# A change to a kernel

A Trainium2 kernel in raw Bass for eight cores. Each change is traced through the code before it is run; then its result is given, and at the end why.

## The inputs

From the reference program:

~~~python
D_MODEL = 1024
BATCH = 8
SEQ = 2048
DEPTH = 2
DEC_BATCH = 128
DEC_SEQ = 1
PAST_LEN = 16384
N_META = 16
POOL_WIDTH = D_MODEL // 2
POOL_WINDOWS = (2, 4, 8, 16)
POOL_GROUPS = len(POOL_WINDOWS)
POOL_GROUP_IN = POOL_WIDTH // POOL_GROUPS
POOL_GROUP_OUT = D_MODEL // POOL_GROUPS
POOL_HIST = max(POOL_WINDOWS) - 1
SSM_WIDTH = D_MODEL // 2
SSM_GROUP_CH = 16
SSM_GROUPS = SSM_WIDTH // SSM_GROUP_CH
SSM_STATE = 64
D_FF = 2816
CONV_W = 3
RMS_EPS = 1e-6
DT_MIN = 1e-3
DT_MAX = 1e-1
IN_COLS = POOL_WIDTH + SSM_WIDTH + 2 * D_MODEL
def setup_inputs(seed: int = 0) -> dict:
    key = jax.random.key(seed)
    ks = jax.random.split(key, 32)
    f32 = jnp.float32
    nrm = lambda k, shape, s: jax.random.normal(k, shape, f32) * s
    n_idx = jnp.arange(SSM_STATE, dtype=f32)
    return {
        "x_prompt": nrm(ks[0], (BATCH, SEQ, D_MODEL), 1.0),
        "x_sample": nrm(ks[1], (DEC_BATCH, DEC_SEQ, D_MODEL), 1.0),
        "state_pool": nrm(ks[2], (DEPTH, DEC_BATCH, POOL_HIST, POOL_WIDTH), 1.0),
        "state_ssm_re": nrm(ks[3], (DEPTH, DEC_BATCH, SSM_GROUPS, SSM_STATE), 0.5),
        "state_ssm_im": nrm(ks[4], (DEPTH, DEC_BATCH, SSM_GROUPS, SSM_STATE), 0.5),
        "state_conv": nrm(ks[5], (DEPTH, DEC_BATCH, CONV_W - 1, D_FF), 1.0),
        "meta_tokens": nrm(ks[6], (N_META, D_MODEL), 1.0),
        "norm1_g": 1.0 + nrm(ks[7], (DEPTH, D_MODEL), 0.01),
        "w_in": nrm(ks[8], (DEPTH, D_MODEL, IN_COLS), D_MODEL ** -0.5),
        "pool_w": nrm(ks[9], (DEPTH, POOL_GROUPS, POOL_GROUP_IN, POOL_GROUP_OUT), POOL_GROUP_IN ** -0.5),
        "pool_scale": 1.0 + nrm(ks[10], (DEPTH, D_MODEL), 0.1),
        "ssm_A_re": -0.5 + nrm(ks[11], (DEPTH, SSM_GROUPS, SSM_STATE), 0.01),
        "ssm_A_im": math.pi * n_idx + nrm(ks[12], (DEPTH, SSM_GROUPS, SSM_STATE), 0.01),
        "ssm_log_dt": jax.random.uniform(ks[13], (DEPTH, SSM_GROUPS), f32,
                                         math.log(DT_MIN), math.log(DT_MAX)),
        "ssm_B_re": nrm(ks[14], (DEPTH, SSM_GROUPS, SSM_STATE, SSM_GROUP_CH), SSM_GROUP_CH ** -0.5),
        "ssm_B_im": nrm(ks[15], (DEPTH, SSM_GROUPS, SSM_STATE, SSM_GROUP_CH), SSM_GROUP_CH ** -0.5),
        "ssm_C_re": nrm(ks[16], (DEPTH, SSM_GROUPS, SSM_GROUP_CH, SSM_STATE), SSM_STATE ** -0.5),
        "ssm_C_im": nrm(ks[17], (DEPTH, SSM_GROUPS, SSM_GROUP_CH, SSM_STATE), SSM_STATE ** -0.5),
        "ssm_D": nrm(ks[18], (DEPTH, SSM_WIDTH), 1.0),
        "w_glu": nrm(ks[19], (DEPTH, SSM_WIDTH, 2 * D_MODEL), SSM_WIDTH ** -0.5),
        "w_out": nrm(ks[20], (DEPTH, D_MODEL, D_MODEL), D_MODEL ** -0.5),
        "norm2_g": 1.0 + nrm(ks[21], (DEPTH, D_MODEL), 0.01),
        "w_up": nrm(ks[22], (DEPTH, D_MODEL, 2 * D_FF), D_MODEL ** -0.5),
        "conv_w": nrm(ks[23], (DEPTH, CONV_W, D_FF), CONV_W ** -0.5),
        "conv_b": nrm(ks[24], (DEPTH, D_FF), 0.02),
        "w_down": nrm(ks[25], (DEPTH, D_FF, D_MODEL), D_FF ** -0.5),
        "norm_f_g": 1.0 + nrm(ks[26], (D_MODEL,), 0.01),
    }
~~~

## The kernel

This version passes the check below. Parts that the changes do not touch are left out, as marked.

~~~python
import numpy as np
from contextlib import ExitStack
import concourse.bass as bass
import concourse.mybir as mybir
from concourse.bass_utils import run_bass_kernel_spmd
F32 = mybir.dt.float32
BF16 = mybir.dt.bfloat16
I32 = mybir.dt.int32
ALU = mybir.AluOpType
AF = mybir.ActivationFunctionType
AX = mybir.AxisListType
NCORES = 8
D = 1024
KT = 8
L = 2
DFF = 2816
FT = 22
NMETA = 16
SEQ = 2048
NPR = NMETA + SEQ
NSM = 16
NTOK = NPR + NSM
NBLK = 3
NU = NBLK * L
CH = 86
TBP = CH * 8
TWO_PI = float(2.0 * np.pi)
NK = 19
KLIST = [0, 1, 2, 3, 4, 5, 6, 7, 8, -8, -7, 7, 6, 5, 4, 3, 2, 1, 0]
V_N1, V_N2, V_NF, V_PSC, V_SSD, V_CW, V_CB, V_END = 0, 16, 32, 40, 56, 64, 196, 240
NTM = TBP + NSM
CB = CH + NSM
WT = 4 + 8 + 4 + FT
class Alloc:
    def __init__(self, nc):
        self.nc = nc
        self.base = (nc.sbuf_base + 63) // 64 * 64
        self.top = nc.sbuf_top
        self.cur = self.base
        self.off = {}
    def size(self, shape, dt):
        n = 1
        for s in shape[1:]:
            n *= s
        return (n * (2 if dt == BF16 else 4) + 63) // 64 * 64
    def new(self, name, shape, dt=F32):
        self.off[name] = self.cur
        self.cur += self.size(shape, dt)
        assert self.cur <= self.top, ("SBUF overflow", name, self.cur, self.top)
        return self.nc.alloc_sbuf_tensor_at(name, shape, dt, offset=self.off[name])
    def at(self, name, shape, dt, off):
        end = off + self.size(shape, dt)
        assert end <= self.top, ("SBUF overflow", name, end, self.top)
        self.off[name] = off
        return self.nc.alloc_sbuf_tensor_at(name, shape, dt, offset=off), end
def halves(nt):
    h = nt // 2
    return [(0, h), (h, nt - h)]
def tokens(b):
    return TBP + (NSM if b == NBLK - 1 else 0)
def build_program():
    nc = bass.Bass("TRN2", target_bir_lowering=False)
    def dram_in(n, s):
        return nc.dram_tensor(n, list(s), F32, kind="ExternalInput").ap()
    def dram_out(n, s):
        return nc.dram_tensor(n, list(s), F32, kind="ExternalOutput").ap()
# ... lines 67 to 93 left out
    o_cp = dram_out("o_cp", [128, L, FT, 2])
    o_csn = dram_out("o_csn", [128, L, FT, 16])
    o_csh = dram_out("o_csh", [L, 16, 1, DFF])
    scr1 = nc.dram_tensor("scr1", [512, 8, 102], BF16, kind="Internal").ap()
    scr2 = nc.dram_tensor("scr2", [512, 8, 102], BF16, kind="Internal").ap()
    A = Alloc(nc)
    xT = A.new("xT", [128, KT, NTM])
    hT = A.new("hT", [128, KT, NTM], BF16)
    rstd = A.new("rstd", [128, NTM])
    vecs = A.new("vecs", [128, V_END])
    ident = A.new("ident", [128, 128])
# ... lines 105 to 115 left out
    hinit = A.new("hinit", [128, 2, 16])
    tini = A.new("tini", [128, 2, 16])
    uhist = A.new("uhist", [128, L, 4, 16])
    ghist = A.new("ghist", [128, L, FT, 2])
    fpad = A.new("fpad", [128, 1])
    wW = [A.new("wW%d" % i, [128, KT, 256], BF16) for i in range(3)]
    zone = A.cur
# ... lines 123 to 132 left out
    Hp = A.new("Hp", [128, 2, 2, 16, CB], BF16)
# ... lines 134 to 152 left out
    mg, o_ = A.at("mg", [128, KT, NTM], BF16, A.off["usT"])
    assert o_ <= A.off["Gt"]
    a_ff, cur = A.at("a_ff", [128, FT, NTM], BF16, zone)
    gS, cbf, gcb, vS, wD = [], [], [], [], []
    for part, name, cols in ((gS, "gS", 2 + NTM), (cbf, "cb", NTM), (gcb, "gc", NTM), (vS, "vS", NTM)):
        for i in range(2):
            t, cur = A.at(name + str(i), [128, cols], F32, cur)
            part.append(t)
    for i in range(2):
        t, cur = A.at("wD%d" % i, [128, FT, 128], BF16, cur)
        wD.append(t)
    stcs, cur = A.at("stcs", [128, FT, 16, 2], F32, cur)
    yT, _ = A.at("yT", [128, KT, NTM], F32, zone)
    sA, sB, sC = [], [], []
    cur = zone
    for l in range(L):
        t, cur = A.at("sA%d" % l, [128, 3, 16], F32, cur)
        sA.append(t)
        t, cur = A.at("sB%d" % l, [128, 2, 16, 16], F32, cur)
        sB.append(t)
        t, cur = A.at("sC%d" % l, [128, 2, 16, 16], F32, cur)
        sC.append(t)
    kk, cur = A.at("kk", [128, 16, NK], F32, cur)
    cc, cur = A.at("cc", [128, 16, CH], F32, cur)
    t16 = []
    for i in range(12):
        t, cur = A.at("t16_%d" % i, [128, 16], F32, cur)
# ... lines 180 to 182 left out
        t, cur = A.at("pk%d" % i, [128, 16, NK], F32, cur)
        pk.append(t)
    pki, cur = A.at("pki", [128, 16, NK], I32, cur)
    PWr, cur = A.at("PWr", [128, 16, NK], F32, cur)
    PWi, cur = A.at("PWi", [128, 16, NK], F32, cur)
    bbr, cur = A.at("bbr", [128, 16, 16], F32, cur)
    bbi, cur = A.at("bbi", [128, 16, 16], F32, cur)
    BTr, cur = A.at("BTr", [128, 16, 128], F32, cur)
    BTi, cur = A.at("BTi", [128, 16, 128], F32, cur)
    Ccr, cur = A.at("Ccr", [128, 16, 128], F32, cur)
    Cci, cur = A.at("Cci", [128, 16, 128], F32, cur)
    RCr, cur = A.at("RCr", [128, 16, 128], F32, cur)
    RCn = Ccr
    Z1, cur = A.at("Z1", [128, 16, 128], F32, cur)
    Z2, cur = A.at("Z2", [128, 16, 128], F32, cur)
# ... lines 198 to 204 left out
    banks = [nc.alloc_psum_tensor("pb%d" % i, [128, 512], F32) for i in range(8)]
    def V(c0):
        return vecs[:, c0:c0 + 1]
    es = ExitStack()
    def sem(n):
        return es.enter_context(nc.semaphore(n))
# ... lines 211 to 214 left out
    s_out = sem("out_stored")
    s_ohs = sem("hs_new_stored")
    s_psn = sem("usn_stored")
    s_csn = [sem("g_sample_stored%d" % i) for i in range(2)]
    s_y = [sem("y_stored%d" % i) for i in range(2)]
    s_w = [sem("wW_landed%d" % i) for i in range(3)]
    s_wg = [sem("wG_landed%d" % i) for i in range(2)]
# ... lines 222 to 230 left out
    s_init = sem("dve_init")
    s_dc = sem("dve_chain")
# ... lines 233 to 244 left out
    s_hT = sem("dve_hT")
# ... lines 246 to 266 left out
    s_po = sem("pe_out")
    s_xo = sem("dve_x_out")
    s_pg = sem("pe_up")
    s_gh = sem("dve_ghist_in")
    s_g = sem("act_g_out")
    s_v = sem("act_v_out")
    s_cb = sem("act_cb")
    s_cc = sem("dve_conv")
    s_gc = sem("act_gelu")
    s_af = sem("dve_aff")
# ... lines 277 to 281 left out
    def phase_mix(u):
        return 1 + 2 * u + u // L
    def phase_ffn(u):
        return phase_mix(u) + 1
    def phase_fin(b):
        return phase_ffn(L * b + L - 1) + 1
    def w_done(i):
        u, k = divmod(i, WT)
        if k < 4:
            return s_pu, 16 * u + 4 * (k + 1)
        if k < 12:
            return s_pm, 80 * u + 10 * (k - 3)
        if k < 16:
            return s_po, 16 * u + 4 * (k - 11)
        return s_pg, 4 * FT * u + 4 * (k - 15)
# ... lines 297 to 302 left out
    def norm_r(b, l, second):
        return 5 * b + 2 * l + second
    def sp_program(e):
# ... lines 306 to 317 left out
        n_out = 0
# ... lines 319 to 325 left out
        for b in range(NBLK):
            last = b == NBLK - 1
            cb = CB if last else CH
            for l in range(L):
                u = L * b + l
                for t in range(4):
# ... lines 332 to 337 left out
                    for s in range(8):
                        e.dma_start(out=U8[16 * s:16 * s + 16, 8 * t:8 * t + 8, 0:cb],
                                    in_=v1[:, 8 * t:8 * t + 8, s, 0:cb]).then_inc(s_u8[t], 16)
                if last:
                    e.wait_ge(s_up, 8 * (u + 1))
                    e.dma_start(out=hsT[:], in_=stp_d[:, l]).then_inc(s_hst, 16)
                    e.wait_ge(s_hpe, 2 * (l + 1))
                    e.dma_start(out=o_hp[:, l], in_=Hend[:, l]).then_inc(s_out, 16)
                    n_out += 16
                    e.dma_start(out=h0s[:], in_=sth_d[:, l]).then_inc(s_h0, 16)
                    e.wait_ge(s_hsn, l + 1)
                    e.dma_start(out=o_hs[:, l], in_=hs_new[:]).then_inc(s_ohs, 16)
                    for g in range(4):
                        e.wait_ge(s_uh, 4 * l + g + 1)
                        e.dma_start(out=o_pp[:, l, g, :], in_=uhist[:, l, g, 1:16]).then_inc(s_out, 16)
                        n_out += 16
                    for g in range(4):
# ... lines 355 to 357 left out
                for j in range(8):
                    e.dma_start(out=v2[:, :, j, 0:cb], in_=Y8[16 * j:16 * j + 16, :, 0:cb]).then_inc(s_scr2, 16)
                e.wait_ge(s_scr2, 128 * (u + 1))
                for t in range(4):
                    e.dma_start(out=ysT[:, t, :, 0:cb], in_=scr2[t * 128:(t + 1) * 128, :, 0:cb]).then_inc(s_ysl[t], 16)
                if last:
                    e.wait_ge(s_fence, phase_mix(u) + 1)
                    e.dma_start(out=stcs[:], in_=stc_d[:, l]).then_inc(s_stc, 16)
                    for j in range(FT):
                        e.wait_ge(s_cc, FT * u + j + 1)
                        e.wait_ge(s_g, 2 * (FT * u + j + 1))
                        e.dma_start(out=o_csn[:, l, j, :], in_=gS[j % 2][:, 2 + TBP:2 + TBP + NSM]).then_inc(s_csn[j % 2], 16)
                        e.dma_start(out=o_cp[:, l, j, :], in_=ghist[:, l, j, :]).then_inc(s_out, 16)
                        n_out += 16
            if not last:
                nt2 = tokens(b + 1)
                for m in range(KT):
# ... lines 375 to 378 left out
                    e.dma_start(out=xT[:, m, 0:nt2],
                                in_=x_tT[m * 128:(m + 1) * 128, (b + 1) * TBP:(b + 1) * TBP + nt2]).then_inc(s_x, 16)
            nt = tokens(b)
            for m in range(KT):
                e.wait_ge(s_yf, 8 * b + m + 1)
                e.dma_start(out=y_allT[m * 128:(m + 1) * 128, b * TBP:b * TBP + nt], in_=ysg[m % 2][:, 0:nt]).then_inc(s_y[m % 2], 16)
        e.wait_ge(s_out, n_out)
        e.wait_ge(s_ohs, 16 * L)
        e.wait_ge(s_psn, 64 * L)
        for i in range(2):
            e.wait_ge(s_csn[i], 16 * L * FT // 2)
        e.wait_ge(s_y[0], 64 * NBLK)
        e.wait_ge(s_y[1], 64 * NBLK)
    def pool_program(e):
        def load_w(i):
            u, k = divmod(i, WT)
            l = u % L
            if i >= 3:
                e.wait_ge(*w_done(i - 3))
            t, s = wW[i % 3], s_w[i % 3]
            vin = w_in[l].rearrange("(kt p) c -> p kt c", p=128)
            if k < 4:
                c0 = (2, 3, 0, 1)[k] * 256
                e.dma_start(out=t[:], in_=vin[:, :, c0:c0 + 256]).then_inc(s, 16)
            elif k < 12:
                m = k - 4
                e.dma_start(out=t[:, :, 0:128], in_=vin[:, :, 1024 + m * 128:1152 + m * 128]).then_inc(s, 16)
                e.dma_start(out=t[:, :, 128:256], in_=vin[:, :, 2048 + m * 128:2176 + m * 128]).then_inc(s, 16)
            elif k < 16:
                m = 2 * (k - 12)
                e.dma_start(out=t[:], in_=w_out[l].rearrange("(kt p) c -> p kt c", p=128)[:, :, m * 128:m * 128 + 256]).then_inc(s, 16)
            else:
                j = k - 16
                vup = w_up[l].rearrange("(kt p) c -> p kt c", p=128)
                e.dma_start(out=t[:, :, 0:128], in_=vup[:, :, j * 128:(j + 1) * 128]).then_inc(s, 16)
                e.dma_start(out=t[:, :, 128:256], in_=vup[:, :, DFF + j * 128:DFF + (j + 1) * 128]).then_inc(s, 16)
        def load_g(u, m):
            if m >= 2:
                e.wait_ge(s_pm, 80 * u + 10 * (m - 1))
            v = w_glu[u % L].rearrange("(kt p) c -> p kt c", p=128)
            e.dma_start(out=wG[m % 2][:, :, 0:128], in_=v[:, :, m * 128:(m + 1) * 128]).then_inc(s_wg[m % 2], 16)
            e.dma_start(out=wG[m % 2][:, :, 128:256], in_=v[:, :, 1024 + m * 128:1152 + m * 128]).then_inc(s_wg[m % 2], 16)
        def load_d(u, m):
            if m >= 2:
                e.wait_ge(s_pd, 16 * u + 2 * (m - 1))
            v = w_down[u % L].rearrange("(kt p) c -> p kt c", p=128)
            e.dma_start(out=wD[m % 2][:], in_=v[:, :, m * 128:(m + 1) * 128]).then_inc(s_wd[m % 2], 16)
        for i in range(3):
            load_w(i)
        for u in range(NU):
            i0 = u * WT
            e.wait_ge(s_fence, phase_mix(u))
            e.dma_start(out=wP[:], in_=pool_w[u % L].rearrange("g p c -> p g c")).then_inc(s_wp, 16)
            load_g(u, 0)
            load_g(u, 1)
            for k in range(WT):
                if k == 16:
                    e.wait_ge(s_fence, phase_ffn(u))
                    load_d(u, 0)
                    load_d(u, 1)
                if i0 + k + 3 < NU * WT:
                    load_w(i0 + k + 3)
                if 4 <= k < 10:
                    load_g(u, k - 2)
            for m in range(2, 8):
                load_d(u, m)
    def pe_program(e):
        freed = [None] * 8
        at = [0]
        def bank(s, n):
            i = at[0] % 8
            at[0] += 1
            if freed[i] is not None:
                e.wait_ge(*freed[i])
            freed[i] = (s, n)
            return banks[i]
# ... lines 455 to 473 left out
        def stats(r, hv):
            for hi, (c0, n) in enumerate(hv):
                pt = bank(s_rt, 2 * r + hi + 1)
                e.wait_ge(s_sqa, 12 * r + 6 * hi + 6)
                e.wait_ge(s_sqd, 4 * r + 2 * hi + 2)
                for m in range(KT):
                    ins = e.matmul(pt[:, 0:n], lhsT=ones[:], rhs=sq[:, m, c0:c0 + n], start=m == 0, stop=m == KT - 1)
                ins.then_inc(s_pst, 1)
        for b in range(NBLK):
# ... lines 483 to 485 left out
            for l in range(L):
# ... lines 487 to 489 left out
                for cg in range(4):
# ... lines 491 to 493 left out
                    for ci in range(2):
                        for hi, (c0, n) in enumerate(hv):
                            z = 4 * (cg % 2) + 2 * ci + hi
                            pt = bank(s_us if cg < 2 else s_up, 8 * u + z + 1)
                            for k in range(KT):
                                if cg == 0 and ci == 0:
                                    e.wait_ge(s_hT, 16 * q1 + 8 * hi + k + 1)
                                ins = e.matmul(pt[:, 0:n], lhsT=wt[:, k, ci * 128:(ci + 1) * 128], rhs=hT[:, k, c0:c0 + n],
                                               start=k == 0, stop=k == KT - 1)
                            ins.then_inc(s_pu, 1)
                for q in range(8):
# ... lines 505 to 528 left out
                for m in range(KT):
# ... lines 530 to 533 left out
                    for hi, (c0, n) in enumerate(hv):
                        z = 16 * u + 2 * m + hi
                        sl = slice(c0, c0 + n)
                        p_gp = bank(s_sg, 3 * z + 1)
                        for k in range(KT):
                            ins = e.matmul(p_gp[:, 0:n], lhsT=wt[:, k, 0:128], rhs=hT[:, k, sl], start=k == 0, stop=k == KT - 1)
                        ins.then_inc(s_pm, 1)
                        p_gs = bank(s_sg, 3 * z + 2)
                        for k in range(KT):
                            ins = e.matmul(p_gs[:, 0:n], lhsT=wt[:, k, 128:256], rhs=hT[:, k, sl], start=k == 0, stop=k == KT - 1)
                        ins.then_inc(s_pm, 1)
                        p_yp = bank(s_mz, 2 * z + 1)
                        e.wait_ge(s_dT, 4 * u + m // 2 + 1)
# ... lines 547 to 569 left out
                for j in range(FT):
                    i = u * WT + 16 + j
                    wt = wW[i % 3]
                    e.wait_ge(s_w[i % 3], w_landed[i])
                    for hi, (c0, n) in enumerate(hv):
                        z = 2 * (FT * u + j) + hi
                        p_g = bank(s_g, z + 1)
                        for k in range(KT):
                            if j == 0:
                                e.wait_ge(s_hT, 16 * q2 + 8 * hi + k + 1)
                            ins = e.matmul(p_g[:, 0:n], lhsT=wt[:, k, 0:128], rhs=hT[:, k, c0:c0 + n], start=k == 0, stop=k == KT - 1)
                        ins.then_inc(s_pg, 1)
                        p_v = bank(s_v, z + 1)
                        for k in range(KT):
                            ins = e.matmul(p_v[:, 0:n], lhsT=wt[:, k, 128:256], rhs=hT[:, k, c0:c0 + n], start=k == 0, stop=k == KT - 1)
                        ins.then_inc(s_pg, 1)
                for m in range(KT):
                    wt = wD[m % 2]
                    e.wait_ge(s_wd[m % 2], 64 * u + 16 * (m // 2 + 1))
                    for hi, (c0, n) in enumerate(hv):
                        pt = bank(s_xd, 16 * u + 2 * m + hi + 1)
                        for k in range(FT):
                            if m == 0 and hi == 0 and k in (0, FT - 2):
                                e.wait_ge(s_af, FT * u + (FT - 2 if k == 0 else FT))
                            ins = e.matmul(pt[:, 0:n], lhsT=wt[:, k, :], rhs=a_ff[:, k, c0:c0 + n], start=k == 0, stop=k == FT - 1)
                        ins.then_inc(s_pd, 1)
            stats(5 * b + 4, hv)
    def act_program(e):
        for l in range(L):
            d0, a0 = 7 * l, 10 * l
            e.wait_ge(s_setl[l], 48)
            e.activation(out=t16[0][:], in_=sA[l][:, 2, :], func=AF.Exp).then_inc(s_sa, 1)
            e.wait_ge(s_sd, d0 + 1)
            e.activation(out=pk[0][:], in_=pk[0][:], func=AF.Exp).then_inc(s_sa, 1)
            e.wait_ge(s_sd, d0 + 2)
            e.activation(out=pk[3][:], in_=pk[2][:], func=AF.Sin, scale=TWO_PI).then_inc(s_sa, 1)
            e.wait_ge(s_sd, d0 + 3)
            e.activation(out=pk[4][:], in_=pk[5][:], func=AF.Sin, scale=TWO_PI).then_inc(s_sa, 1)
            e.wait_ge(s_sd, d0 + 4)
            e.activation(out=Ei[l][:], in_=Ei[l][:], func=AF.Sin, scale=TWO_PI).then_inc(s_sa, 1)
            e.wait_ge(s_sd, d0 + 5)
            e.activation(out=Er[l][:], in_=Er[l][:], func=AF.Sin, scale=TWO_PI).then_inc(s_sa, 1)
            e.wait_ge(s_sd, d0 + 6)
            e.copy(out=Cout[l][:, :, 0, :], in_=Ccr[:]).then_inc(s_sa, 1)
            e.wait_ge(s_sd, d0 + 7)
            e.copy(out=RCbr[0:64, :, 0, :], in_=RCr[0:64])
            e.copy(out=RCbr[64:128, :, 1, :], in_=RCr[64:128]).then_inc(s_sa, 1)
            e.copy(out=BTrb[:], in_=BTr[:]).then_inc(s_sa, 1)
            e.copy(out=BTib[:], in_=BTi[:]).then_inc(s_sa, 1)
            for ri in range(2):
                for q in range(4):
# ... lines 621 to 624 left out
        at = [16 * L]
        def bank(n=1):
            i = at[0] % 8
            at[0] += n
            return banks[i]
        def squares(r, hv, src):
            if r >= 1:
                e.wait_ge(s_pst, 2 * r)
            for hi, (c0, n) in enumerate(hv):
                for m in range(KT):
                    if m % 4 != 3:
                        e.activation(out=sq[:, m, c0:c0 + n], in_=src[:, m, c0:c0 + n], func=AF.Square).then_inc(s_sqa, 1)
        def roots(r, hv):
            for hi, (c0, n) in enumerate(hv):
                e.wait_ge(s_pst, 2 * r + hi + 1)
                e.activation(out=rt[:, c0:c0 + n], in_=bank()[:, 0:n], func=AF.Sqrt, scale=1.0 / D, bias=epsb[:]).then_inc(s_rt, 1)
        for b in range(NBLK):
# ... lines 642 to 645 left out
            for l in range(L):
# ... lines 647 to 672 left out
                for q in range(8):
                    pt = bank()
                    e.wait_ge(s_pt, 8 * u + q + 1)
                    if q == 0:
                        e.wait_ge(s_hp, 2 * u + 2)
                    e.copy(out=Y8[:, 4 * q:4 * q + 4, 0:cb], in_=pt[:].rearrange("p (g c) -> p g c", g=4)[:, :, 0:cb]).then_inc(s_y8, 1)
                for t in range(4):
                    e.wait_ge(s_yst, 4 * u + t + 1)
# ... lines 681 to 687 left out
                for m in range(KT):
                    for hi, (c0, n) in enumerate(hv):
# ... lines 690 to 693 left out
                        e.wait_ge(s_pm, 5 * z + 1)
                        e.activation(out=sg[hi][:, 0, 0:n], in_=p_gp[:, 0:n], func=AF.Sigmoid).then_inc(s_sg, 1)
                        e.wait_ge(s_pm, 5 * z + 2)
                        e.activation(out=sg[hi][:, 1, 0:n], in_=p_gs[:, 0:n], func=AF.Sigmoid).then_inc(s_sg, 1)
                        e.wait_ge(s_pm, 5 * z + 5)
                        e.activation(out=sg[hi][:, 2, 0:n], in_=p_z2[:, 0:n], func=AF.Sigmoid).then_inc(s_sg, 1)
                bank(16)
                e.wait_ge(s_fence, phase_ffn(u))
                squares(norm_r(b, l, 1), hv, xT)
                roots(norm_r(b, l, 1), hv)
                for j in range(FT):
                    f = FT * u + j
                    gs_, vs_, cb_, gc_ = gS[j % 2], vS[j % 2], cbf[j % 2], gcb[j % 2]
                    if j >= 2:
                        e.wait_ge(s_cc, f - 1)
                        e.wait_ge(s_af, f - 1)
                        if last:
                            e.wait_ge(s_csn[j % 2], 16 * (l * FT // 2 + j // 2))
                    for hi, (c0, n) in enumerate(hv):
                        z = 2 * f + hi
                        p_g, p_v = bank(), bank()
                        e.wait_ge(s_pg, 2 * z + 1)
                        e.copy(out=gs_[:, 2 + c0:2 + c0 + n], in_=p_g[:, 0:n]).then_inc(s_g, 1)
                        e.wait_ge(s_pg, 2 * z + 2)
                        e.copy(out=vs_[:, c0:c0 + n], in_=p_v[:, 0:n]).then_inc(s_v, 1)
                    e.wait_ge(s_gh, f + 1)
                    e.wait_ge(s_g, 2 * f + 2)
                    e.activation(out=cb_[:, 0:TBP], in_=gs_[:, 0:TBP], func=AF.Identity,
                                 scale=V(V_CW + l * 3 * FT + j), bias=V(V_CB + l * FT + j)).then_inc(s_cb, 1)
                    e.wait_ge(s_cc, f + 1)
                    e.activation(out=gc_[:, 0:nt], in_=cb_[:, 0:nt], func=AF.Gelu_apprx_tanh).then_inc(s_gc, 1)
                bank(16)
            e.wait_ge(s_fence, phase_fin(b))
            for m in range(1, KT, 2):
                e.copy(out=yT[:, m, 0:nt], in_=xT[:, m, 0:nt]).then_inc(s_ya, 1)
            r = 5 * b + 4
            e.wait_ge(s_pst, 2 * r)
# ... lines 731 to 734 left out
    def dve_program(e):
        chain = [0]
        def tick():
            chain[0] += 1
            return chain[0]
        def tt(out, a, c, op):
            return e.tensor_tensor(out=out, in0=a, in1=c, op=op)
        e.memset(ones[:], 1.0).then_inc(s_init, 1)
        e.memset(epsb[:], 1e-6).then_inc(s_init, 1)
        e.memset(Hend[:], 0.0).then_inc(s_init, 1)
        e.memset(uhist[:], 0.0).then_inc(s_init, 1)
        e.memset(ghist[:], 0.0).then_inc(s_init, 1)
        e.memset(hinit[:], 0.0).then_inc(s_init, 1)
        e.wait_ge(s_const, 64)
        e.wait_ge(s_kc, 32)
        for l in range(L):
# ... lines 751 to 753 left out
            def bc(t):
                return t[:].unsqueeze(2).to_broadcast([128, 16, NK])
            e.wait_ge(s_setl[l], 48)
            e.tensor_scalar(out=lid[:], in0=sA[l][:, 1, :], scalar1=1.0 / TWO_PI, scalar2=None, op0=ALU.mult).then_inc(s_dc, 1)
            n_lid = tick()
            e.wait_ge(s_sa, a0 + 1)
# ... lines 760 to 773 left out
            tt(pk[2][:], pk[1][:], pk[2][:], ALU.subtract).then_inc(s_sd, 1)
            e.tensor_scalar(out=pk[4][:], in0=pk[1][:], scalar1=0.25, scalar2=None, op0=ALU.add).then_inc(s_dc, 1)
            e.wait_ge(s_dc, tick())
            e.tensor_copy(out=pki[:], in_=pk[4][:]).then_inc(s_dc, 1)
# ... lines 778 to 839 left out
            def b16(t):
                return t[:].unsqueeze(2).to_broadcast([128, 16, 16])
# ... lines 842 to 855 left out
            def v4(t):
                return t[:].rearrange("p g (k q) -> p g k q", k=8)
            def vb(ap):
                return ap.unsqueeze(2).to_broadcast([128, 16, 8, 16])
            def pb_(ap):
                return ap.unsqueeze(3).to_broadcast([128, 16, 8, 16])
            def cmul(outr, outi, vr, vi, pr, pi):
                tt(v4(Z1), vb(vr), pb_(pr), ALU.mult).then_inc(s_dc, 1)
                tick()
                tt(v4(Z2), vb(vi), pb_(pi), ALU.mult).then_inc(s_dc, 1)
                e.wait_ge(s_dc, tick())
                tt(outr[:], Z1[:], Z2[:], ALU.subtract).then_inc(s_dc, 1)
                e.wait_ge(s_dc, tick())
                tt(v4(Z1), vb(vr), pb_(pi), ALU.mult).then_inc(s_dc, 1)
                tick()
                tt(v4(Z2), vb(vi), pb_(pr), ALU.mult).then_inc(s_dc, 1)
                e.wait_ge(s_dc, tick())
# ... lines 873 to 911 left out
        at = [16 * L]
        def bank(n=1):
            i = at[0] % 8
            at[0] += n
            return banks[i]
        def squares(r, hv, src):
            for hi, (c0, n) in enumerate(hv):
                for m in range(3, KT, 4):
                    tt(sq[:, m, c0:c0 + n], src[:, m, c0:c0 + n], src[:, m, c0:c0 + n], ALU.mult).then_inc(s_sqd, 1)
        def recips(r, hi, c0, n):
            e.wait_ge(s_rt, 2 * r + hi + 1)
            e.reciprocal(out=rstd[:, c0:c0 + n], in_=rt[:, c0:c0 + n]).then_inc(s_dc, 1)
            return tick()
        def norm(r, gcol, hv):
            squares(r, hv, xT)
            bank(2)
            for hi, (c0, n) in enumerate(hv):
                e.wait_ge(s_dc, recips(r, hi, c0, n))
                for m in range(KT):
                    e.scalar_tensor_tensor(out=hT[:, m, c0:c0 + n], in0=xT[:, m, c0:c0 + n], scalar=V(gcol + m),
                                           in1=rstd[:, c0:c0 + n], op0=ALU.mult, op1=ALU.mult).then_inc(s_hT, 1)
        for b in range(NBLK):
            last = b == NBLK - 1
# ... lines 935 to 937 left out
            for l in range(L):
# ... lines 939 to 947 left out
                for g in range(4):
                    for hi, (c0, n) in enumerate(hv):
                        pt = bank()
                        e.wait_ge(s_pu, 16 * u + 8 + 2 * g + hi + 1)
                        e.tensor_copy(out=upT[:, g, 16 + c0:16 + c0 + n], in_=pt[:, 0:n]).then_inc(s_up, 1)
                R8, e1r, e1i = sm[:, 0, :], sm[:, 1, :], sm[:, 2, :]
                Hr, Hi_ = Hend[:, l, 0, :], Hend[:, l, 1, :]
# ... lines 955 to 1033 left out
                    def bb(ap):
                        return ap.unsqueeze(2).to_broadcast([128, 16, 16])
# ... lines 1036 to 1105 left out
                for m in range(KT):
                    for hi, (c0, n) in enumerate(hv):
# ... lines 1108 to 1121 left out
                        e.wait_ge(s_dc, tick())
                        tt(mg[:, m, c0:c0 + n], g0, g2, ALU.add).then_inc(s_mg, 1)
                for m in range(KT):
                    for hi, (c0, n) in enumerate(hv):
                        pt = bank()
                        z = 16 * u + 2 * m + hi + 1
                        e.wait_ge(s_po, z)
                        tt(xT[:, m, c0:c0 + n], xT[:, m, c0:c0 + n], pt[:, 0:n], ALU.add).then_inc(s_xo, 1)
                if last:
                    e.wait_ge(s_ohs, 16 * (l + 1))
                    e.wait_ge(s_psn, 64 * (l + 1))
                e.wait_ge(s_xo, 16 * (u + 1))
                e.memset(fpad[:], 0.0).then_inc(s_fence, 1)
                norm(norm_r(b, l, 1), V_N2 + l * 8, hv)
                bank(4 * FT)
                if last:
                    e.wait_ge(s_stc, 16 * (l + 1))
                for j in range(FT):
                    f = FT * u + j
                    gs_, vs_, cb_, gc_ = gS[j % 2], vS[j % 2], cbf[j % 2], gcb[j % 2]
                    cw = [V(V_CW + (l * 3 + k) * FT + j) for k in range(3)]
                    bias = V(V_CB + l * FT + j)
                    if u >= L or j >= 2:
                        e.wait_ge(s_cc, f if j < 2 else f - 1)
                    e.tensor_copy(out=gs_[:, 0:2], in_=ghist[:, l, j, :]).then_inc(s_gh, 1)
                    e.wait_ge(s_gh, f + 1)
                    e.wait_ge(s_g, 2 * f + 2)
                    e.wait_ge(s_cb, f + 1)
                    e.scalar_tensor_tensor(out=cb_[:, 0:TBP], in0=gs_[:, 1:1 + TBP], scalar=cw[1], in1=cb_[:, 0:TBP],
                                           op0=ALU.mult, op1=ALU.add).then_inc(s_dc, 1)
                    e.wait_ge(s_dc, tick())
                    e.scalar_tensor_tensor(out=cb_[:, 0:TBP], in0=gs_[:, 2:2 + TBP], scalar=cw[2], in1=cb_[:, 0:TBP],
                                           op0=ALU.mult, op1=ALU.add)
                    if last:
                        cs = cb_[:, TBP:TBP + NSM]
                        e.tensor_scalar(out=cs, in0=stcs[:, j, :, 0], scalar1=cw[0], scalar2=bias, op0=ALU.mult, op1=ALU.add).then_inc(s_dc, 1)
                        e.wait_ge(s_dc, tick())
                        e.scalar_tensor_tensor(out=cs, in0=stcs[:, j, :, 1], scalar=cw[1], in1=cs, op0=ALU.mult, op1=ALU.add).then_inc(s_dc, 1)
                        e.wait_ge(s_dc, tick())
                        e.scalar_tensor_tensor(out=cs, in0=gs_[:, 2 + TBP:2 + TBP + NSM], scalar=cw[2], in1=cs, op0=ALU.mult, op1=ALU.add)
                    e.tensor_copy(out=ghist[:, l, j, :], in_=gs_[:, TBP:TBP + 2]).then_inc(s_cc, 1)
                    e.wait_ge(s_gc, f + 1)
                    e.wait_ge(s_v, 2 * f + 2)
                    tt(a_ff[:, j, 0:nt], gc_[:, 0:nt], vs_[:, 0:nt], ALU.mult).then_inc(s_af, 1)
                for m in range(KT):
                    for hi, (c0, n) in enumerate(hv):
                        pt = bank()
                        z = 16 * u + 2 * m + hi + 1
                        e.wait_ge(s_pd, z)
                        tt(xT[:, m, c0:c0 + n], xT[:, m, c0:c0 + n], pt[:, 0:n], ALU.add).then_inc(s_xd, 1)
                if last:
                    e.wait_ge(s_csn[0], 8 * (l + 1) * FT)
                    e.wait_ge(s_csn[1], 8 * (l + 1) * FT)
                e.wait_ge(s_xd, 16 * (u + 1))
                e.memset(fpad[:], 0.0).then_inc(s_fence, 1)
            for m in range(0, KT, 2):
                e.tensor_copy(out=yT[:, m, 0:nt], in_=xT[:, m, 0:nt]).then_inc(s_yd, 1)
            r = 5 * b + 4
            e.wait_ge(s_ya, 4 * b + 4)
# ... lines 1181 to 1205 left out
    def fm(v, ntile):
        v = np.asarray(v, f32)
        lead = v.shape[:-1]
        return np.ascontiguousarray(np.moveaxis(v.reshape(lead + (ntile, 128)), -1, 0))
# ... lines 1210 to 1218 left out
    def gl(a):
        a = np.asarray(a, f32)
        rest = a.shape[3:]
        a = a.reshape((L, 16, 2, 64) + rest)
        a = np.moveaxis(a, (2, 3), (0, 1))
        return np.ascontiguousarray(a.reshape((128, L, 16) + rest))
# ... lines 1225 to 1240 left out
_PROG = None
# ... lines 1242 to 1286 left out
def kernel(**inp):
    global _PROG
    f32 = np.float32
    if _PROG is None:
        _PROG = build_program()
# ... lines 1292 to 1294 left out
    P = [assemble_core(r) for r in res.results]
# ... lines 1296 to 1303 left out
~~~

## The check

Each version is built for the chip and then run in the instruction-level simulator with its race detector on. The run must end, and the outputs must be finite and agree with the reference within bounds. A version can fail by a data race, a semaphore race, a deadlock, NaN or inf, wrong values, a read of memory that it has not written, or a refusal by the build. The simulator fills memory that was never written with NaN and refuses most reads of bytes that still belong to an earlier tile. The race detector takes semaphore waits and drains, with what follows from them, as order. Queue order serves between TensorE's matmuls and transposes, except in the row-tile case below; on another engine it does not order a compute instruction's write after an earlier compute instruction's read, whatever the distance. It also counts as data races, when nothing orders them, two engines on one PSUM bank and 32-partition quadrant, reads included; two matmuls from different row tiles of one tiling mode into one bank and quadrant; and two Pool instructions in which different Q7 cores both read or both write the same 16 partitions, the cores being counted from each operand's start partition. A wait on an engine's compute instruction covers its earlier compute instructions. Most reads of SBUF or PSUM bytes last written under another tensor's name are refused, padding included.

## Change 1, to the kernel above

~~~diff
--- before.py
+++ after.py
@@ -98,7 +98,8 @@
     scr2 = nc.dram_tensor("scr2", [512, 8, 102], BF16, kind="Internal").ap()
     A = Alloc(nc)
     xT = A.new("xT", [128, KT, NTM])
-    hT = A.new("hT", [128, KT, NTM], BF16)
+    hT = A.new("hT", [128, KT, 2 + NTM], BF16)
+    htail = A.new("htail", [128, L, KT, 2], BF16)
     rstd = A.new("rstd", [128, NTM])
     vecs = A.new("vecs", [128, V_END])
     ident = A.new("ident", [128, 128])
@@ -116,7 +117,6 @@
     hinit = A.new("hinit", [128, 2, 16])
     tini = A.new("tini", [128, 2, 16])
     uhist = A.new("uhist", [128, L, 4, 16])
-    ghist = A.new("ghist", [128, L, FT, 2])
     fpad = A.new("fpad", [128, 1])
     wW = [A.new("wW%d" % i, [128, KT, 256], BF16) for i in range(3)]
     zone = A.cur
@@ -153,11 +153,15 @@
     mg, o_ = A.at("mg", [128, KT, NTM], BF16, A.off["usT"])
     assert o_ <= A.off["Gt"]
     a_ff, cur = A.at("a_ff", [128, FT, NTM], BF16, zone)
-    gS, cbf, gcb, vS, wD = [], [], [], [], []
-    for part, name, cols in ((gS, "gS", 2 + NTM), (cbf, "cb", NTM), (gcb, "gc", NTM), (vS, "vS", NTM)):
-        for i in range(2):
-            t, cur = A.at(name + str(i), [128, cols], F32, cur)
-            part.append(t)
+    cbf, gcb, wD = [], [], []
+    for i in range(4):
+        t, cur = A.at("cb%d" % i, [128, NTM // 2], F32, cur)
+        cbf.append(t)
+    for i in range(4):
+        t, cur = A.at("gc%d" % i, [128, NTM // 2], F32, cur)
+        gcb.append(t)
+    gsn, cur = A.at("gsn", [128, FT, 2 + NSM], F32, cur)
+    cur = max(cur, A.off["Hp"])
     for i in range(2):
         t, cur = A.at("wD%d" % i, [128, FT, 128], BF16, cur)
         wD.append(t)
@@ -215,7 +219,7 @@
     s_out = sem("out_stored")
     s_ohs = sem("hs_new_stored")
     s_psn = sem("usn_stored")
-    s_csn = [sem("g_sample_stored%d" % i) for i in range(2)]
+    s_csn = sem("gsn_stored")
     s_y = [sem("y_stored%d" % i) for i in range(2)]
     s_w = [sem("wW_landed%d" % i) for i in range(3)]
     s_wg = [sem("wG_landed%d" % i) for i in range(2)]
@@ -267,9 +271,8 @@
     s_po = sem("pe_out")
     s_xo = sem("dve_x_out")
     s_pg = sem("pe_up")
-    s_gh = sem("dve_ghist_in")
-    s_g = sem("act_g_out")
-    s_v = sem("act_v_out")
+    s_hh = sem("dve_h_halo")
+    s_g = sem("act_gsn")
     s_cb = sem("act_cb")
     s_cc = sem("dve_conv")
     s_gc = sem("act_gelu")
@@ -363,12 +366,9 @@
                 if last:
                     e.wait_ge(s_fence, phase_mix(u) + 1)
                     e.dma_start(out=stcs[:], in_=stc_d[:, l]).then_inc(s_stc, 16)
-                    for j in range(FT):
-                        e.wait_ge(s_cc, FT * u + j + 1)
-                        e.wait_ge(s_g, 2 * (FT * u + j + 1))
-                        e.dma_start(out=o_csn[:, l, j, :], in_=gS[j % 2][:, 2 + TBP:2 + TBP + NSM]).then_inc(s_csn[j % 2], 16)
-                        e.dma_start(out=o_cp[:, l, j, :], in_=ghist[:, l, j, :]).then_inc(s_out, 16)
-                        n_out += 16
+                    e.wait_ge(s_g, FT * (l + 1))
+                    e.dma_start(out=o_csn[:, l], in_=gsn[:, :, 2:2 + NSM]).then_inc(s_csn, 16)
+                    e.dma_start(out=o_cp[:, l], in_=gsn[:, :, 0:2]).then_inc(s_csn, 16)
             if not last:
                 nt2 = tokens(b + 1)
                 for m in range(KT):
@@ -385,8 +385,7 @@
         e.wait_ge(s_out, n_out)
         e.wait_ge(s_ohs, 16 * L)
         e.wait_ge(s_psn, 64 * L)
-        for i in range(2):
-            e.wait_ge(s_csn[i], 16 * L * FT // 2)
+        e.wait_ge(s_csn, 32 * L)
         e.wait_ge(s_y[0], 64 * NBLK)
         e.wait_ge(s_y[1], 64 * NBLK)
     def pool_program(e):
@@ -498,7 +497,7 @@
                             for k in range(KT):
                                 if cg == 0 and ci == 0:
                                     e.wait_ge(s_hT, 16 * q1 + 8 * hi + k + 1)
-                                ins = e.matmul(pt[:, 0:n], lhsT=wt[:, k, ci * 128:(ci + 1) * 128], rhs=hT[:, k, c0:c0 + n],
+                                ins = e.matmul(pt[:, 0:n], lhsT=wt[:, k, ci * 128:(ci + 1) * 128], rhs=hT[:, k, 2 + c0:2 + c0 + n],
                                                start=k == 0, stop=k == KT - 1)
                             ins.then_inc(s_pu, 1)
                 for q in range(8):
@@ -534,13 +533,14 @@
                     for hi, (c0, n) in enumerate(hv):
                         z = 16 * u + 2 * m + hi
                         sl = slice(c0, c0 + n)
+                        hsl = slice(2 + c0, 2 + c0 + n)
                         p_gp = bank(s_sg, 3 * z + 1)
                         for k in range(KT):
-                            ins = e.matmul(p_gp[:, 0:n], lhsT=wt[:, k, 0:128], rhs=hT[:, k, sl], start=k == 0, stop=k == KT - 1)
+                            ins = e.matmul(p_gp[:, 0:n], lhsT=wt[:, k, 0:128], rhs=hT[:, k, hsl], start=k == 0, stop=k == KT - 1)
                         ins.then_inc(s_pm, 1)
                         p_gs = bank(s_sg, 3 * z + 2)
                         for k in range(KT):
-                            ins = e.matmul(p_gs[:, 0:n], lhsT=wt[:, k, 128:256], rhs=hT[:, k, sl], start=k == 0, stop=k == KT - 1)
+                            ins = e.matmul(p_gs[:, 0:n], lhsT=wt[:, k, 128:256], rhs=hT[:, k, hsl], start=k == 0, stop=k == KT - 1)
                         ins.then_inc(s_pm, 1)
                         p_yp = bank(s_mz, 2 * z + 1)
                         e.wait_ge(s_dT, 4 * u + m // 2 + 1)
@@ -573,15 +573,17 @@
                     e.wait_ge(s_w[i % 3], w_landed[i])
                     for hi, (c0, n) in enumerate(hv):
                         z = 2 * (FT * u + j) + hi
-                        p_g = bank(s_g, z + 1)
+                        p_g = bank(s_cc, z + 1)
                         for k in range(KT):
                             if j == 0:
                                 e.wait_ge(s_hT, 16 * q2 + 8 * hi + k + 1)
-                            ins = e.matmul(p_g[:, 0:n], lhsT=wt[:, k, 0:128], rhs=hT[:, k, c0:c0 + n], start=k == 0, stop=k == KT - 1)
+                            if j == 0 and k == 0 and hi == 0:
+                                e.wait_ge(s_hh, 2 * u + 1)
+                            ins = e.matmul(p_g[:, 0:2 + n], lhsT=wt[:, k, 0:128], rhs=hT[:, k, c0:c0 + 2 + n], start=k == 0, stop=k == KT - 1)
                         ins.then_inc(s_pg, 1)
-                        p_v = bank(s_v, z + 1)
+                        p_v = bank(s_af, z + 1)
                         for k in range(KT):
-                            ins = e.matmul(p_v[:, 0:n], lhsT=wt[:, k, 128:256], rhs=hT[:, k, c0:c0 + n], start=k == 0, stop=k == KT - 1)
+                            ins = e.matmul(p_v[:, 0:n], lhsT=wt[:, k, 128:256], rhs=hT[:, k, 2 + c0:2 + c0 + n], start=k == 0, stop=k == KT - 1)
                         ins.then_inc(s_pg, 1)
                 for m in range(KT):
                     wt = wD[m % 2]
@@ -590,7 +592,7 @@
                         pt = bank(s_xd, 16 * u + 2 * m + hi + 1)
                         for k in range(FT):
                             if m == 0 and hi == 0 and k in (0, FT - 2):
-                                e.wait_ge(s_af, FT * u + (FT - 2 if k == 0 else FT))
+                                e.wait_ge(s_af, 2 * FT * u + 2 * (FT - 2 if k == 0 else FT))
                             ins = e.matmul(pt[:, 0:n], lhsT=wt[:, k, :], rhs=a_ff[:, k, c0:c0 + n], start=k == 0, stop=k == FT - 1)
                         ins.then_inc(s_pd, 1)
             stats(5 * b + 4, hv)
@@ -701,27 +703,28 @@
                 e.wait_ge(s_fence, phase_ffn(u))
                 squares(norm_r(b, l, 1), hv, xT)
                 roots(norm_r(b, l, 1), hv)
+                def gelu(f, n):
+                    e.wait_ge(s_cc, f + 1)
+                    if f >= 4:
+                        e.wait_ge(s_af, f - 3)
+                    e.activation(out=gcb[f % 4][:, 0:n], in_=cbf[f % 4][:, 0:n], func=AF.Gelu_apprx_tanh).then_inc(s_gc, 1)
                 for j in range(FT):
-                    f = FT * u + j
-                    gs_, vs_, cb_, gc_ = gS[j % 2], vS[j % 2], cbf[j % 2], gcb[j % 2]
-                    if j >= 2:
-                        e.wait_ge(s_cc, f - 1)
-                        e.wait_ge(s_af, f - 1)
-                        if last:
-                            e.wait_ge(s_csn[j % 2], 16 * (l * FT // 2 + j // 2))
                     for hi, (c0, n) in enumerate(hv):
-                        z = 2 * f + hi
-                        p_g, p_v = bank(), bank()
-                        e.wait_ge(s_pg, 2 * z + 1)
-                        e.copy(out=gs_[:, 2 + c0:2 + c0 + n], in_=p_g[:, 0:n]).then_inc(s_g, 1)
-                        e.wait_ge(s_pg, 2 * z + 2)
-                        e.copy(out=vs_[:, c0:c0 + n], in_=p_v[:, 0:n]).then_inc(s_v, 1)
-                    e.wait_ge(s_gh, f + 1)
-                    e.wait_ge(s_g, 2 * f + 2)
-                    e.activation(out=cb_[:, 0:TBP], in_=gs_[:, 0:TBP], func=AF.Identity,
-                                 scale=V(V_CW + l * 3 * FT + j), bias=V(V_CB + l * FT + j)).then_inc(s_cb, 1)
-                    e.wait_ge(s_cc, f + 1)
-                    e.activation(out=gc_[:, 0:nt], in_=cb_[:, 0:nt], func=AF.Gelu_apprx_tanh).then_inc(s_gc, 1)
+                        f = 2 * (FT * u + j) + hi
+                        npr = n - NSM if (last and hi == 1) else n
+                        p_g = bank(2)
+                        e.wait_ge(s_pg, 2 * f + 1)
+                        if f >= 4:
+                            e.wait_ge(s_gc, f - 3)
+                        e.activation(out=cbf[f % 4][:, 0:npr], in_=p_g[:, 0:npr], func=AF.Identity,
+                                     scale=V(V_CW + l * 3 * FT + j), bias=V(V_CB + l * FT + j)).then_inc(s_cb, 1)
+                        if npr < n:
+                            if j == 0 and l > 0:
+                                e.wait_ge(s_csn, 32 * l)
+                            e.copy(out=gsn[:, j, :], in_=p_g[:, npr:n + 2]).then_inc(s_g, 1)
+                        if f > 2 * FT * u:
+                            gelu(f - 1, hv[(f - 1) % 2][1])
+                gelu(2 * FT * (u + 1) - 1, hv[1][1])
                 bank(16)
             e.wait_ge(s_fence, phase_fin(b))
             for m in range(1, KT, 2):
@@ -743,7 +746,7 @@
         e.memset(epsb[:], 1e-6).then_inc(s_init, 1)
         e.memset(Hend[:], 0.0).then_inc(s_init, 1)
         e.memset(uhist[:], 0.0).then_inc(s_init, 1)
-        e.memset(ghist[:], 0.0).then_inc(s_init, 1)
+        e.memset(htail[:], 0.0).then_inc(s_init, 1)
         e.memset(hinit[:], 0.0).then_inc(s_init, 1)
         e.wait_ge(s_const, 64)
         e.wait_ge(s_kc, 32)
@@ -928,7 +931,7 @@
             for hi, (c0, n) in enumerate(hv):
                 e.wait_ge(s_dc, recips(r, hi, c0, n))
                 for m in range(KT):
-                    e.scalar_tensor_tensor(out=hT[:, m, c0:c0 + n], in0=xT[:, m, c0:c0 + n], scalar=V(gcol + m),
+                    e.scalar_tensor_tensor(out=hT[:, m, 2 + c0:2 + c0 + n], in0=xT[:, m, c0:c0 + n], scalar=V(gcol + m),
                                            in1=rstd[:, c0:c0 + n], op0=ALU.mult, op1=ALU.mult).then_inc(s_hT, 1)
         for b in range(NBLK):
             last = b == NBLK - 1
@@ -1133,36 +1136,47 @@
                 e.wait_ge(s_xo, 16 * (u + 1))
                 e.memset(fpad[:], 0.0).then_inc(s_fence, 1)
                 norm(norm_r(b, l, 1), V_N2 + l * 8, hv)
-                bank(4 * FT)
+                e.tensor_copy(out=hT[:, :, 0:2], in_=htail[:, l]).then_inc(s_hh, 1)
+                e.wait_ge(s_hh, 2 * u + 1)
+                e.wait_ge(s_hT, 32 * u + 32)
+                e.tensor_copy(out=htail[:, l], in_=hT[:, :, TBP:TBP + 2]).then_inc(s_hh, 1)
                 if last:
                     e.wait_ge(s_stc, 16 * (l + 1))
+                def product(f, p_v):
+                    j = f // 2 - FT * u
+                    c0, n = hv[f % 2]
+                    e.wait_ge(s_gc, f + 1)
+                    e.wait_ge(s_pg, 2 * f + 2)
+                    tt(a_ff[:, j, c0:c0 + n], gcb[f % 4][:, 0:n], p_v[:, 0:n], ALU.mult).then_inc(s_af, 1)
+                before = None
                 for j in range(FT):
-                    f = FT * u + j
-                    gs_, vs_, cb_, gc_ = gS[j % 2], vS[j % 2], cbf[j % 2], gcb[j % 2]
-                    cw = [V(V_CW + (l * 3 + k) * FT + j) for k in range(3)]
-                    bias = V(V_CB + l * FT + j)
-                    if u >= L or j >= 2:
-                        e.wait_ge(s_cc, f if j < 2 else f - 1)
-                    e.tensor_copy(out=gs_[:, 0:2], in_=ghist[:, l, j, :]).then_inc(s_gh, 1)
-                    e.wait_ge(s_gh, f + 1)
-                    e.wait_ge(s_g, 2 * f + 2)
-                    e.wait_ge(s_cb, f + 1)
-                    e.scalar_tensor_tensor(out=cb_[:, 0:TBP], in0=gs_[:, 1:1 + TBP], scalar=cw[1], in1=cb_[:, 0:TBP],
-                                           op0=ALU.mult, op1=ALU.add).then_inc(s_dc, 1)
-                    e.wait_ge(s_dc, tick())
-                    e.scalar_tensor_tensor(out=cb_[:, 0:TBP], in0=gs_[:, 2:2 + TBP], scalar=cw[2], in1=cb_[:, 0:TBP],
-                                           op0=ALU.mult, op1=ALU.add)
-                    if last:
-                        cs = cb_[:, TBP:TBP + NSM]
-                        e.tensor_scalar(out=cs, in0=stcs[:, j, :, 0], scalar1=cw[0], scalar2=bias, op0=ALU.mult, op1=ALU.add).then_inc(s_dc, 1)
+                    for hi, (c0, n) in enumerate(hv):
+                        f = 2 * (FT * u + j) + hi
+                        npr = n - NSM if (last and hi == 1) else n
+                        p_g, p_v = bank(), bank()
+                        cb_ = cbf[f % 4]
+                        cw = [V(V_CW + (l * 3 + k) * FT + j) for k in range(3)]
+                        if npr < n:
+                            cs = cb_[:, npr:n]
+                            e.tensor_scalar(out=cs, in0=stcs[:, j, :, 0], scalar1=cw[0], scalar2=V(V_CB + l * FT + j),
+                                            op0=ALU.mult, op1=ALU.add).then_inc(s_dc, 1)
+                            e.wait_ge(s_dc, tick())
+                            e.scalar_tensor_tensor(out=cs, in0=stcs[:, j, :, 1], scalar=cw[1], in1=cs, op0=ALU.mult, op1=ALU.add).then_inc(s_dc, 1)
+                            tick()
+                        e.wait_ge(s_cb, f + 1)
+                        if npr < n:
+                            e.wait_ge(s_g, FT * l + j + 1)
+                        e.scalar_tensor_tensor(out=cb_[:, 0:npr], in0=p_g[:, 1:1 + npr], scalar=cw[1], in1=cb_[:, 0:npr],
+                                               op0=ALU.mult, op1=ALU.add).then_inc(s_dc, 1)
                         e.wait_ge(s_dc, tick())
-                        e.scalar_tensor_tensor(out=cs, in0=stcs[:, j, :, 1], scalar=cw[1], in1=cs, op0=ALU.mult, op1=ALU.add).then_inc(s_dc, 1)
-                        e.wait_ge(s_dc, tick())
-                        e.scalar_tensor_tensor(out=cs, in0=gs_[:, 2 + TBP:2 + TBP + NSM], scalar=cw[2], in1=cs, op0=ALU.mult, op1=ALU.add)
-                    e.tensor_copy(out=ghist[:, l, j, :], in_=gs_[:, TBP:TBP + 2]).then_inc(s_cc, 1)
-                    e.wait_ge(s_gc, f + 1)
-                    e.wait_ge(s_v, 2 * f + 2)
-                    tt(a_ff[:, j, 0:nt], gc_[:, 0:nt], vs_[:, 0:nt], ALU.mult).then_inc(s_af, 1)
+                        if npr < n:
+                            e.scalar_tensor_tensor(out=cs, in0=p_g[:, 2 + npr:2 + n], scalar=cw[2], in1=cs, op0=ALU.mult, op1=ALU.add)
+                        e.scalar_tensor_tensor(out=cb_[:, 0:npr], in0=p_g[:, 2:2 + npr], scalar=cw[2], in1=cb_[:, 0:npr],
+                                               op0=ALU.mult, op1=ALU.add).then_inc(s_cc, 1)
+                        if before is not None:
+                            product(*before)
+                        before = (f, p_v)
+                product(*before)
                 for m in range(KT):
                     for hi, (c0, n) in enumerate(hv):
                         pt = bank()
@@ -1170,8 +1184,7 @@
                         e.wait_ge(s_pd, z)
                         tt(xT[:, m, c0:c0 + n], xT[:, m, c0:c0 + n], pt[:, 0:n], ALU.add).then_inc(s_xd, 1)
                 if last:
-                    e.wait_ge(s_csn[0], 8 * (l + 1) * FT)
-                    e.wait_ge(s_csn[1], 8 * (l + 1) * FT)
+                    e.wait_ge(s_csn, 32 * (l + 1))
                 e.wait_ge(s_xd, 16 * (u + 1))
                 e.memset(fpad[:], 0.0).then_inc(s_fence, 1)
             for m in range(0, KT, 2):
~~~

### Trace

1. The hunks in order.
 - `hT` gains two leading columns. `htail` [128, L, KT, 2] BF16 is new and `ghist` goes.
 - `gS` and `vS` go. `cbf` and `gcb` become four half-width buffers each, and `gsn` is new. `wD` starts at `max(cur, A.off["Hp"])`.
 - `s_csn` becomes one semaphore, `s_hh` is new, `s_gh` and `s_v` go, and `s_g` is redefined.
 - SP stores `gsn` with two DMAs per layer, and its final wait becomes `32 * L`.
 - PE reads `hT` shifted by 2. `p_g` is 2+n wide, freed by `s_cc`; `p_v` is freed by `s_af`; the down waits double.
 - ACT convolves tap 0 straight from PSUM and runs GELU one half late.
 - DVE memsets `htail`, shifts the norm output, copies halo and tail, reads `p_g` and `p_v` from PSUM, and delays the product by one half.

2. Space. `hT` grows 11264 to 11296 bytes, padded to 11328 (+64). `htail` is 64 bytes and `ghist` gave back 352 (384 padded), so the persistent part shrinks. In the zone, `a_ff` is 30976, four `cb` 5632, four `gc` 5632 and `gsn` 22*18*4 = 1584 padded to 1600: 43840 in all. Old parts before `wD` ended at 53632. If `Hp` lies above 43840, `wD` plus `stcs` take 14080 from `Hp`, against 13056 for `Hp` itself, which already fits with further buffers behind it. The full total cannot be formed, because the neighbours are left out; nothing printed points to an overflow.

3. Columns. `halves(688)` gives (0,344),(344,344); the last block's 704 gives (0,352),(352,352). Token t sits at `hT` column 2+t. `rhs=hT[:, k, c0:c0 + 2 + n]` puts token c0-2+c at `p_g` column c. Tap 0 reads 0:npr, tap 1 reads 1:1+npr, tap 2 reads 2:2+npr: tokens t-2, t-1, t. Last half: npr = 336, `gsn` takes columns 336:354, 18 wide, tokens 686 to 703. Its first two are the prompt tail and the other 16 are samples. Sample tap 2 reads 338:354, tokens 688 to 703. Width 354 stays inside one 512-column bank.

4. Is the halo correct and ordered? `e.tensor_copy(out=hT[:, :, 0:2], in_=htail[:, l])` increments `s_hh` to 2u+1, and PE holds its first up matmul with `e.wait_ge(s_hh, 2 * u + 1)`. The tail copy reads columns 688:690, tokens 686 and 687, after `e.wait_ge(s_hT, 32 * u + 32)`: two norms of 16 increments per unit. It overwrites `htail` only after the halo read is waited on. The next read of the same layer is at u+2; unit u+1's wait for 2u+3 covers the write at 2u+2. At u=0 and 1 the memset precedes many waited DVE instructions. Zero h gives zero g, as the old zero `ghist` did.

5. Could the next norm overwrite `hT` columns 688:690 before the tail copy has read them? Queue order does not serve on DVE for that. The later `e.wait_ge(s_dc, tick())` in the convolution waits on later DVE instructions and covers the copy. PE's reads of the halo are closed by `e.wait_ge(s_xd, 16 * (u + 1))`, since the down matmuls follow them.

6. Bank counters. PE takes four per j. ACT takes `bank(2)` twice per j; DVE takes two banks per half. Each reaches 88, and DVE's removed `bank(4 * FT)` is replaced exactly.

7. May PE reuse `p_g` while ACT still reads it? It waits `(s_cc, f+1)`. That increment sits on the last DVE reader, which waited `s_cb` f+1 and, for samples, `e.wait_ge(s_g, FT * l + j + 1)`. For l=0, j=0 that is 1; for l=1, j=21 it is 44, matching the copies issued. Both waits also stand before tap 1, DVE's first read of the bank, so ACT and DVE never read one `p_g` bank together, as the Trainium skill's PSUM page demands by bank and quadrant. `p_v` has DVE as its only reader and `s_af` as its release.

8. Does the delayed order deadlock? DVE order is conv 0, conv 1, product 0, conv 2, product 1. ACT order is tap 0, tap 1, gelu 0, tap 2, gelu 1. Middle trip f=10: PE's `p_g` needs conv 6, `p_v` needs product 6, which stands after conv 7. Tap 10 needs gelu 6 (`s_gc` 7); gelu 9 then needs conv 9 and product 5 (`s_af` 6). Each named item is earlier. At the end ACT runs `gelu(2 * FT * (u + 1) - 1, ...)` and DVE `product(*before)`, so the counts reach 44(u+1).

9. Four-slot reuse. Tap f writes `cbf[f % 4]` after gelu f-4, which itself waited on conv f-4. Gelu f writes `gcb[f % 4]` after product f-4. A suspicion: DVE writes `cs` before waiting `s_cb`, so can gelu f-4 still be reading? Product f-4 ran before conv f-2 on DVE and waited `s_gc` f-3, which is gelu f-4 complete. The bytes npr:n are disjoint from tap 0's 0:npr. In the unit's first pair, conv hi=0 and its `s_cb` wait already precede.

10. DVE chain for samples: the scalar op is waited on, the second takes the next tick, and the wait after tap 1 covers both. The unmarked tap 2 of `cs` precedes the `s_cc` instruction, which covers it. Gelu reads 0:n, all written. Each DVE instruction has one PSUM tensor and one SBUF tensor, within the skill's limit; outputs go to SBUF.

11. `gsn` storage. SP waits `FT * (l + 1)`, then two DMAs raise `s_csn` by 32. ACT waits `32 * l` before layer 1's first copy; DVE waits `32 * (l + 1)` before its fence frees the zone. Layer 1's increments need `s_g` 44, hence follow ACT's wait. `s_out` loses the `o_cp` stores and `n_out` loses them too.

12. Down waits: `2 * FT * u + 2 * (FT - 2)` is 40 at u=0, j 0 to 19 in both halves; then 44. Moving `wD` onto `Hp` is fenced: `load_d` waits `phase_ffn(u)`, after `s_xo` and thus after PE's mix reads. `w_done` still counts four `s_pg` per j.

13. Weighing: no fault stands. The riskiest new access is DVE's early `cs` write into a rotating `cbf` slot, closed by `e.wait_ge(s_gc, f + 1)` in the product four halves earlier. What remains uncertain is space around `Hp` and unseen users of zone bytes. The forecast is that this version passes.

Verdict before the run: it passes the check (chance of passing: 89 in 100).

### Result

The version passed the check. It also gave the right result on a Trainium2 chip.

## Why change 1 passed

A near version failed with a data race:

~~~text
PsumBankConflict: PSUM bank conflict (core 0): DVE READ(pb2) and the earlier Activation READ(pb2) both use PSUM bank 2, partitions 0-31, and nothing orders them: the earlier instruction is Activation instruction #932 and engine DVE is only synchronized with Activation instructions through #931.
Prior Instruction I-2834 : ACT TensorCopy out=[dt.float32@gsn_112_set:[[396, 128], [1, 18]]] in=[dt.float32@pb2_set+336:[[512, 128], [1, 18]]]  update:S[act_gsn]++1
[cut]
~~~

From that version to this one:

~~~diff
--- before.py
+++ after.py
@@ -1165,9 +1165,10 @@
                             tick()
                         e.wait_ge(s_cb, f + 1)
+                        if npr < n:
+                            e.wait_ge(s_g, FT * l + j + 1)
                         e.scalar_tensor_tensor(out=cb_[:, 0:npr], in0=p_g[:, 1:1 + npr], scalar=cw[1], in1=cb_[:, 0:npr],
                                                op0=ALU.mult, op1=ALU.add).then_inc(s_dc, 1)
                         e.wait_ge(s_dc, tick())
                         if npr < n:
-                            e.wait_ge(s_g, FT * l + j + 1)
                             e.scalar_tensor_tensor(out=cs, in0=p_g[:, 2 + npr:2 + n], scalar=cw[2], in1=cs, op0=ALU.mult, op1=ALU.add)
                         e.scalar_tensor_tensor(out=cb_[:, 0:npr], in0=p_g[:, 2:2 + npr], scalar=cw[2], in1=cb_[:, 0:npr],
~~~

The easiest place to break is the second half of the last block. There ACT reads `p_g` twice: tap 0 (`in_=p_g[:, 0:npr]`, counted by `s_cb`), then `e.copy(out=gsn[:, j, :], in_=p_g[:, npr:n + 2]).then_inc(s_g, 1)`. DVE's tap 1 reads the same bank at columns 1:337.

The columns overlap only at 336, and both accesses are reads. The check's stated rule still counts two engines on one PSUM bank and quadrant as a race, reads included. The Trainium skill's PSUM page says the same of the chip: ScalarE reads against VectorE reads collided on 20 of 20 executes.

`e.wait_ge(s_cb, f + 1)` covers tap 0 but not the copy behind it. The line that keeps this right is `e.wait_ge(s_g, FT * l + j + 1)` before tap 1.

The near version had that wait only before the sample tap 2. Its message names the ACT copy `pb2_set+336`, 18 wide, as instruction #932, with DVE synchronized only through #931; the code issues tap 0 right before that copy. The DVE reader is not named in the printed part, but tap 1 is the only DVE read of `p_g` that stood ahead of the `s_g` wait. Moving the wait above tap 1 is the whole difference. PE's reuse is closed as well: `p_g = bank(s_cc, z + 1)` waits for DVE's last reader, which stands behind both ACT reads in either version.

The trace in hindsight. The forecast was right. Step 7 decided it: it quotes the `s_g` wait and concludes that ACT and DVE never read one `p_g` bank together, which is the near version's fault. Step 13 ranked the early `cs` write as riskiest instead.

Step 10 is false in "Each DVE instruction has one PSUM tensor and one SBUF tensor": the first two sample operations read only SBUF (`stcs`, then `stcs` and `cs`), as do the two `htail` copies. The limit of one PSUM input still holds.

Step 2's "further buffers behind it" and step 12's account of who reads `Hp` rested partly on left-out lines. The pass settles for this version the doubt of step 13 about space and unseen zone users.

To carry over. When a change lets two engines read a matmul result straight from PSUM, check that the second engine's first read waits for every earlier read of that bank by the other, including a conditional copy behind the one its semaphore counts.
